# A change to a kernel

A Trainium2 kernel in raw Bass. Each change is traced through the code before it is run; then its result is given, and at the end why.

## The inputs

From the reference program:

~~~python
D_MODEL = 1024
BATCH = 1
SEQ = 512
DEPTH = 1
LRU_WIDTH = 1024
LRU_BLOCKS = 16
LRU_BLOCK_W = LRU_WIDTH // LRU_BLOCKS
CONV_WIDTH = 4
LRU_C = 8.0
HEAD_DIM = 64
N_Q_HEADS = 16
N_KV_HEADS = 4
Q_PER_KV = N_Q_HEADS // N_KV_HEADS
ATTN_WIDTH = N_Q_HEADS * HEAD_DIM
KV_WIDTH = N_KV_HEADS * HEAD_DIM
WINDOW = 128
BLOCK = 128
ROPE_THETA = 10000.0
D_FF = 2816
MACARON_SCALE = 0.5
NORM_EPS = 1e-6
MASK_VALUE = -1e30
IN_WIDTH = 2 * LRU_WIDTH + ATTN_WIDTH + 2 * KV_WIDTH + 2 * D_MODEL
IN_SPLITS = (
    LRU_WIDTH,
    2 * LRU_WIDTH,
    2 * LRU_WIDTH + ATTN_WIDTH,
    2 * LRU_WIDTH + ATTN_WIDTH + KV_WIDTH,
    2 * LRU_WIDTH + ATTN_WIDTH + 2 * KV_WIDTH,
    2 * LRU_WIDTH + ATTN_WIDTH + 2 * KV_WIDTH + D_MODEL,
)
DEPTH_2 = 2
GRID_W = 64
CTX_LEN = 256
N_EVEN = (DEPTH_2 + 1) // 2
N_ODD = DEPTH_2 // 2
EPS = 1e-6
FOURIER_GROUPS = 4
FOURIER_GROUP_DIM = 128
FOURIER_WIDTH = FOURIER_GROUPS * FOURIER_GROUP_DIM
CONV_GROUPS = 4
CONV_WIDTH_2 = 512
CONV_K = 3
def setup_inputs(seed=0):
    out = dict(first_inputs(seed))
    for name, value in second_inputs(seed + 1).items():
        if name != "x":
            out[name + "_2"] = value
    return out
def setup_inputs(seed=0):
    import zlib
    import numpy as np
    out = dict(_drawn_inputs(seed))
    spreads = {}
    factors = {'lru_b_a': 8.0,
     'lru_b_x': 8.0,
     'attn_sinks': 4.373,
     'ffn2_post_g': 2.977,
     'ctx_2': 4.66,
     'b_mod_2': 4.467,
     'norm_mix_g_2': 6.726,
     'norm_ffn_g_2': 35.295,
     'q_norm_g_2': 64.0,
     'k_norm_g_2': 64.0,
     'sink_logit_2': 8.0,
     'b_router_g_2': 64.0,
     'b_router_e_2': 64.0}
    for name, (base, spread) in spreads.items():
        noise = np.random.default_rng([zlib.crc32(name.encode()), seed]).standard_normal(out[name].shape)
        drawn = base * np.exp(spread * noise) if base else spread * noise
        out[name] = __import__('jax').numpy.asarray(drawn.astype(out[name].dtype))
    for name, factor in factors.items():
        out[name] = (out[name] * factor).astype(out[name].dtype)
    return out
~~~

## The kernel

This version passes the check below. Parts that the changes do not touch are left out, as marked.

~~~python
from contextlib import ExitStack
import numpy as np
import concourse.bass as bass
from concourse import mybir
F32 = mybir.dt.float32
F32R = mybir.dt.float32r
I32 = mybir.dt.int32
U32 = mybir.dt.uint32
ACT = mybir.ActivationFunctionType
ALU = mybir.AluOpType
AX = mybir.AxisListType
P = 128
D = 1024
KT = D // P
S = 512
C = 256
SC = S + C
# ... lines 18 to 23 left out
NE = 32
NG = 4
EF = 512
MB = 64
NBMAX = -(-2 * SC // MB) + NE
TABW = NBMAX + 1
# ... lines 30 to 37 left out
XBR, QT, KV, VT, GA, GATE, GL, PL, PA, OUT1 = 0, 8, 16, 18, 20, 28, 36, 44, 52, 60
# ... lines 39 to 61 left out
    rounds, loads, plan, at = 1, 0, {}, {"w": 0, "d": 0}
# ... lines 63 to 72 left out
CONSTS = [("ident", 128), ("ones", 128), ("swap1", 128), ("swap2", 128), ("headsum", 128), ("before", 128),
          ("mask1", 256), ("mask2", 384), ("eps", 1), ("half", 1), ("gdesc", NG), ("edesc", NE), ("head", 4 * P), ("of_head", 32), ("tri_lt", NE), ("tri_le", NE), ("count", max(TABW, MB)), ("spread", MB), ("tok", 2 * TT), ("thr", 16)]
DFT = [("cs_d", 2 * P), ("c_ctx", 2 * C), ("s_ctx", 2 * C), ("c_lat", 4 * S), ("s_lat", 4 * S)]
def offsets(fields):
    at, out = 0, {}
# ... lines 78 to 84 left out
def program(nc, d):
    ctx = ExitStack()
    with ctx:
        def sb(name, shape, dt=F32):
            return ctx.enter_context(nc.sbuf_tensor(name, shape, dt))
        def sem(name):
            return ctx.enter_context(nc.semaphore(name))
# ... lines 92 to 102 left out
        w_low = [sb(f"w_low{s}", [P, SLOT], F32R) for s in range(2)]
        u_split = sb("u_split", [P, KT * SC], F32R)
        u_high = u_split[:, 0:KT * S].rearrange("p (k t) -> p k t", k=KT)
        u_low = sb("u_low", [P, KT, S], F32R)
        w_high = sb("w_high", [P, 2, PIECE], F32R)
        act_high = sb("act_high", [P, FT, S], F32R)
        act_low = sb("act_low", [P, FT, S], F32R)
        sb("big_rest", [P, BIG - 2 * FT * S])
        tabs_split = sb("tabs_split", [P, 4, S], F32R)
        cxt = cxt_s[:, :].rearrange("p (k t) -> p k t", k=KT)
        lat = sb("lat", [P, KT, S])
        vecs = sb("vecs", [P, VEC_N])
        consts = sb("consts", [P, CONST_N])
        mod = sb("mod", [P, 2, 6, KT, 2])
        amod = sb("amod", [P, 2, 2, 2, KT])
        half_g = sb("half_g", [P, 2, KT])
        lam8 = sb("lam8", [P, 8, KT])
        small = sb("small", [P, 96])
        rs = sb("rs", [P, SC])
        tmp = sb("tmp", [P, 4, S])
# ... lines 123 to 184 left out
        ac = part(24 * SC, [TT, 2 * P])
        u2_low = u_split[:, :].rearrange("p (k t) -> p k t", k=KT)
        y_at = 16 * SC - FT * S
        y_low = flat[1][:, y_at:y_at + KT * SC].rearrange("p (k t) -> p k t", k=KT)
        u2_high = y_low
        y_high = flat[0][:, 0:KT * SC].rearrange("p (k t) -> p k t", k=KT)
        ring_at = 24 * SC - FT * S, FT * S - PIECE
        assert TT * 2 * P >= PIECE and 24 * SC + TT * 2 * P + DFT_AT["c_lat"][0] <= FT * S + ring_at[1]
        even_ring = [flat[1][:, a:a + PIECE] for a in ring_at]
        ffn_ring = [w_high[:, h, :] for h in range(2)]
        dft = part(24 * SC + TT * 2 * P, [DFT_AT["c_lat"][0]])
        csd = dft[:, 0:2 * P]
        c_ctx = dft[:, 2 * P:2 * P + 2 * C].rearrange("p (l t) -> p l t", l=2)
        s_ctx = dft[:, 2 * P + 2 * C:2 * P + 4 * C].rearrange("p (l t) -> p l t", l=2)
        c_lat = ar_f[:, 0:4 * S].rearrange("p (l t) -> p l t", l=4)
        s_lat = tmp[:, :, :]
        sq_out = part(m0_at + 2 * D, [KT, S])
        assert att2 <= FT * S and KT * SC <= ring_at[0]
        h_high, h_low = flat[1][:, 0:KT * SC].rearrange("p (k t) -> p k t", k=KT), u2_low
        wslot = [part(2048 * c, [2048]) for c in range(6)]
        wside = [v[:, 0:2048] for v in slot] + [ar_f[:, c * 2048:(c + 1) * 2048] for c in range(2)] + \
            [v[:, :, :].rearrange("p a t -> p (a t)") for v in (tabs, tmp)]
        m0 = 6 * 2048
        xg = part(m0, [D])
        xT = part(m0 + D, [KT, MB])
        hsil = part(m0 + D + EF, [EF])
        hmul = part(m0 + 2 * D, [EF])
        hT = part(m0 + 2 * D + EF, [EF // P, MB])
        ysb = part(m0 + 2 * D + EF + 256, [D])
        scal = part(m0 + 3 * D + 256 + EF, [12, TT])
        third_at = m0 + 3 * D + 256 + EF + 12 * TT
        wthird = [ar_u[:, c * 2048:(c + 1) * 2048] for c in (0, 2, 1)] + [part(third_at + c * 2048, [2048]) for c in range(3)]
        wsets = [wslot, wside, wthird]
        rotated = 10
        assert m0 == m0_at
        yrows = [[part((2 * t + x) * D, [D]) for x in range(2)] for t in range(TT)]
        row_bufs = [xg] + [part(third_at + n * D, [D]) for n in range(2)] + [part(m0 + D, [D])]
        rt = third_at + 2 * D
        lg = part(rt, [TT, ROUTE])
        lgT = part(m0 + D, [SC])
        ge = part(rt + 216, [TT, NG])
        gsel = part(rt + 240, [TT, NG])
        ecand = part(rt + 264, [TT, NE])
        elog = part(rt + 456, [TT, NE])
        oh = [part(rt + 648 + 192 * n, [TT, NE]) for n in range(2)]
        choices = part(rt + 648, [2, TT, NE])
        both = part(rt + 1032, [TT, NE])
        picked = part(rt + 1032, [2, TT, NE])
        rank = part(rt + 1224, [TT, NE])
        over = part(rt + 1416, [TT, NE])
        wr = part(rt + 1608, [KT, ROUTE])
        nbb = part(rt + 1968, [P])
        cmpb = part(rt + 2096, [TABW + 1])
        col = part(rt + 2096 + TABW + 1, [8])
        pos_f = part(rt + 2200, [2, 2, TT])
        place = part(rt + 2200 + 4 * TT, [2, TT])
        at_place = part(m0 + D, [2 * TT, P])
        in_block = part(m0 + D + 2 * TT * P, [2 * TT, TABW])
        used, tab_f = (part(rt + 2200 + 6 * TT + TABW * n, [TABW]) for n in range(2))
        tab_u = sb("tab_u", [P, TABW], U32)
        out_u = sb("out_u", [P, TABW], U32)
        idx_u = sb("idx_u", [P, 1], U32)
        put_u = sb("put_u", [P, 1], U32)
        exp_i = sb("exp_i", [1, TABW + 2], I32)
        two_banks = [ctx.enter_context(nc.psum_tensor(f"bank{2 * i}_{2 * i + 1}", [P, 1024], F32)) for i in range(2)]
        bank = [two_banks[i // 2][:, (i % 2) * 512:(i % 2 + 1) * 512] for i in range(4)]
        bank += [ctx.enter_context(nc.psum_tensor(f"bank{i}", [P, 512], F32)) for i in range(4, 8)]
        loaded, vecs_loaded, x_loaded = sem("loaded"), sem("vecs_loaded"), [sem(f"x_loaded{n}") for n in range(4)]
        small_loaded, dft_loaded = sem("small_loaded"), sem("dft_loaded")
        wload = [sem(f"wload{s}") for s in range(2)]
        full = [sem(f"full{j}") for j in range(4)]
        free = [sem(f"free{j}") for j in range(4)]
        phase_done = sem("phase_done")
        mod_load = [sem(f"mod_load{h}") for h in range(2)]
        mod_done, crow_loaded, crow_ready, tabs_loaded = (sem(n) for n in ("mod_done", "crow_loaded", "crow_ready", "tabs_loaded"))
        an_ready, lat_ready, vh_ready, v_ready = (sem(n) for n in ("an_ready", "lat_ready", "vh_ready", "v_ready"))
        sqk_ready, pair_ready, pair_summed = (sem(n) for n in ("sqk_ready", "pair_ready", "pair_summed"))
        sqd_ready, acc_ready = (sem(n) for n in ("sqd_ready", "acc_ready"))
        silu_ready, scaled_ready = sem("silu_ready"), sem("scaled_ready")
        sq_ready, ssum_ready, std_ready, u_ready = (sem(n) for n in ("sq_ready", "ssum_ready", "std_ready", "u_ready"))
        cond_ready, cxt_loaded, csq_ready = sem("cond_ready"), sem("cxt_loaded"), sem("csq_ready")
        wh_ready, wh_used, wl_ready = sem("wh_ready"), sem("wh_used"), sem("wl_ready")
        mh_ready, mu_ready, mx_ready = (sem(n) for n in ("mh_ready", "mu_ready", "mx_ready"))
        un_ready, ah_ready, act_ready = (sem(n) for n in ("un_ready", "ah_ready", "act_ready"))
        xc_ready, roped = sem("xc_ready"), sem("roped")
        lin_full, lin_free = sem("lin_full"), sem("lin_free")
        gx_ready, decay_ready, msq_ready, mult_ready = (sem(n) for n in ("gx_ready", "decay_ready", "msq_ready", "mult_ready"))
        rcol_full, rcol_ready = sem("rcol_full"), sem("rcol_ready")
        gate_ready = sem("gate_ready")
        rope_full, rope_free = sem("rope_full"), sem("rope_free")
        qsq_ready, qsum_full, qstd_ready, qn_ready = (sem(n) for n in ("qsq_ready", "qsum_full", "qstd_ready", "qn_ready"))
        qrec_ready, qspread_full = sem("qrec_ready"), sem("qspread_full")
        s_full, s_evac, max_ready = (sem(n) for n in ("s_full", "s_evac", "max_ready"))
        exp_ready, t_full, t_evac = (sem(n) for n in ("exp_ready", "t_full", "t_evac"))
        rec_ready, rec_full, rec_copied, o_full, o_evac = (sem(n) for n in ("rec_ready", "rec_full", "rec_copied", "o_full", "o_evac"))
        ac_full, ac_ready, dft_full = (sem(n) for n in ("ac_full", "ac_ready", "dft_full"))
        mrg_ready = sem("mrg_ready")
        routing = {n: sem(n) for n in ("lg_full", "lg_copied", "exps_in", "exps", "routed", "route_sums", "expert", "table",
                                       "xt_tr", "xt_cp", "xt_out", "y_last", "got0", "got1", "sum_ready", "sum_tr", "sum_read")}
        moe = [routing | {n: sem(f"{n}_{l}") for n in
                          ("gathered", "xt_full", "xt_ready", "gate_full",
                           "up_full", "sg_ready", "h_ready", "htp_full", "ht_ready", "y_ready", "y_written",
                           "w2_done")} for l in range(2)]
        mload = [[sem(f"mload{g}_{l}") for g in range(3)] for l in range(2)]
        sload = [[sem(f"sload{g}_{l}") for g in range(3)] for l in range(2)]
        tload = [sem(f"tload{g}") for g in range(3)]
        mdone = [[sem(f"mdone{c}_{l}") for c in range(2)] for l in range(2)]
        stored = sem("stored")
        block = ctx.enter_context(nc.Block())
        TILES_OF = [TT, LT]
        GROUP = (0, 1, 0, 1, 2, 2)
        def loads(l, b, g):
            if b % 3 == 0:
                return mload[l][g], 32 * (b // 3 + 2)
            if b % 3 == 1:
                return sload[l][g], 32 * (b // 3 + 2)
            return tload[g], 32 * ((rotated // 3) * l + b // 3 + 1)
        ROUTED = "onehot", "nblk", "cmp"
        ROUTE_SUMS = "logits", "counts", "ranks", "starts", "exp_row", "tab_full"
        def routed(l, step):
            return (len(ROUTED) + 2 * TT) * l + ROUTED.index(step) + 1
        def placed(l, n):
            return (len(ROUTED) + 2 * TT) * l + len(ROUTED) + n
        def route_sum(l, step):
            return len(ROUTE_SUMS) * l + ROUTE_SUMS.index(step) + 1
        EARLY_ROWS = 4
        class Phase:
            def __init__(self, eng):
                self.eng, self.n = eng, 0
            def end(self):
                self.n += 1
                self.eng.drain().then_inc(phase_done, 1)
                self.eng.wait_ge(phase_done, 4 * self.n)
        UNITS = 4 * KT
        Y_ORDER = [0, 4, 5, 1, 6, 7, 2, 3]
        R_EO, L_EO, W_EO = plan["even_out"][0], plan["even_out"][1], PIECES_BEFORE["even_out"]
        HALVES = [slice(h * PIECE, (h + 1) * PIECE) for h in range(2)]
        def in_ring(p):
            return flat[0][:, FT * S - (4 - p) * PIECE:FT * S - (3 - p) * PIECE] if p in (2, 3) else even_ring[p % 2]
        R_EI, L_EI, W_EI = plan["even_in"][0], plan["even_in"][1], PIECES_BEFORE["even_in"]
        STREAMS = (0, 0, S), (1, S, C)
        def out_ring(p):
            return hx[:, 0:PIECE] if p == 0 else even_ring[p % 2]
        def unit(second, U):
            n, kv, i = U // 8, U // 4 % 2, U % 4
            lo, hi = max(n - 1, 0), (min(n + 1, LT - 1) if second else n) + 1
            return 4 * kv + i, n, kv, lo, hi, (lo - n + 1) * P, hi - lo + (2 if second else 0)
        def turned(second, U, g=0):
            return (UNITS if second else 0) + sum(-(-2 * unit(second, u)[6] // 4) for u in range(U)) + g
        HEAD_TILES = [kt2[:, x, a:b] for x in range(2) for a, b in ((0, S), (S, SC))] + [qt2[:, x, :] for x in range(KT)]
        ROTATED = [0, 2] + list(range(4, 4 + KT))
        NORMS = f[0:8, 4:7, :]
        R_QKV, L_QKV, W_QKV = plan["qkv"][0], plan["qkv"][1], PIECES_BEFORE["qkv"]
        SQ_DONE = 2 * KT
        def width(T):
            return HEAD_TILES[T].shape[1]
        def qkv_ring(p):
            return flat[1][:, KT * SC + p % 4 * PIECE:KT * SC + (p % 4 + 1) * PIECE]
        def ffn_piece(q):
            if q < 4 * GU_ROUNDS:
                j = q % 4
                return j // 2, slice((j % 2) * PIECE, (j % 2 + 1) * PIECE), q % 4
            T, p = divmod(q - 4 * GU_ROUNDS, DOWN_PIECES)
            return T % 2, slice(p * PIECE, min((p + 1) * PIECE, SLOT)), q % 4
        def ring_of(p):
            return p if p < 4 else p % 2
        def piece_at(p):
            return p % 4 // 2, slice((p % 2) * PIECE, (p % 2 + 1) * PIECE)
        R_MIX, W_MIX = plan["mixer"][0], PIECES_BEFORE["mixer"]
        ATT_STEPS = 3 * (UNITS + 3)
# ... lines 355 to 366 left out
        def _(sp):
# ... lines 368 to 373 left out
            def stream(name, its, first=0):
                r0, l0, c0 = plan[name]
                with sp.Fori(first, its) as i:
                    for s in range(2):
                        sp.wait_ge(full[2 * s + 1], r0 + i)
                        sp.dma_start(slot[s][:, 0:CHUNK],
                                     d["w"][bass.ds(c0 + 2 * i + s, 1)].rearrange("a p n -> (a p) n")).then_inc(wload[s], 16)
            def stream_down(name):
                r0, l0, c0 = plan[name]
                with sp.Fori(0, 2) as i:
                    for t in range(4):
# ... lines 385 to 389 left out
                        sp.dma_start(slot[s][:, :],
                                     d["wd"][bass.ds(c0 + 4 * i + t, 1)].rearrange("a p n -> (a p) n")).then_inc(wload[s], 16)
            def stream_paired(name, its):
                r0, l0, c0 = plan[name]
                with sp.Fori(0, its) as i:
                    for s in range(2):
# ... lines 396 to 398 left out
                        sp.dma_start(slot[s][:, 0:CHUNK],
                                     d["w"][bass.ds(c0 + 2 * i + s, 1)].rearrange("a p n -> (a p) n")).then_inc(wload[s], 16)
            def stream_experts(l):
# ... lines 402 to 406 left out
                def load(c, e, n=0, wanted=None):
                    dst = wsets[n][c].rearrange("p (k f) -> p k f", k=4 if c < 4 else 2)
                    src = (w1, w3, w2)[c // 2][bass.ds(e + l * NE, 1), c % 2].rearrange("e p k f -> (e p) k f")
                    sp.dma_start(dst, src, cond=wanted).then_inc((mload[l], sload[l], tload)[n][GROUP[c]], 16)
                def block_of(b, done, n=0):
                    e = sp.value_load(exp_i[0:1, bass.ds(b, 1)], min_val=0, max_val=NE - 1)
# ... lines 413 to 438 left out
                last = sp.value_load(exp_i[0:1, TABW:TABW + 1], min_val=15, max_val=NBMAX - 1)
                pairs = sp.value_load(exp_i[0:1, TABW + 1:TABW + 2], min_val=2, max_val=NBMAX // 2 - rotated // 2)
# ... lines 441 to 458 left out
                for b in range(3, rotated):
                    block_of(b, b - 2, b % 3)
                block_of(rotated, rotated - 2, 1)
                block_of(rotated + 1, rotated, 0)
                with sp.Fori(1, pairs) as i:
                    block_of(2 * i + rotated, 2 * i + rotated - 1, 1)
                    block_of(2 * i + rotated + 1, 2 * i + rotated, 0)
                with sp.Fori(2 * pairs + rotated, last + 1) as b:
                    block_of(b, b, 1)
                sp.wait_ge(q["gate_full"], last + 1)
# ... lines 469 to 482 left out
            for t in range(LT):
                sp.wait_ge(moe[1]["sum_read"], TT + t + 1)
                sp.dma_start(d["out"][:, :, t * P:(t + 1) * P], lat[:, :, t * P:(t + 1) * P]).then_inc(stored, 16)
            sp.wait_ge(stored, 16 * LT)
        @block.tensor
        def _(pe):
            phase = Phase(pe)
            norms = [0]
            def split_products(out, piece, low, high, ready, first, last, free_piece=True, low_ready=None):
                n = len(high)
                for k in range(n):
                    if ready:
                        ready(k)
# ... lines 496 to 501 left out
                for k in range(n):
                    mm = nc.tensor.matmul(out, piece[1][k], high[k], start=False, stop=(last and k == n - 1))
# ... lines 504 to 512 left out
            def opening(J, r0, w0, piece):
# ... lines 514 to 518 left out
                for k in range(KT):
                    pe.wait_ge(v_ready, KT * J + k + 1)
                    last = k == KT - 1
                    for j in range(3):
# ... lines 523 to 525 left out
                        if last:
                            mm.then_inc(wh_used, 1)
                        if j < 2:
                            mm = nc.tensor.matmul(bank[j][:, :], wl[k], uh[k], start=False, stop=last)
                            if last:
# ... lines 531 to 539 left out
            def gate_up(n, J):
# ... lines 541 to 552 left out
                with pe.Fori(1, GU_ROUNDS) as i:
                    for j in range(4):
                        tile(j, w0 + j + 1 + i * 4, r0 + i)
            def split_round(name, i, w0, parts, ready, rings=ffn_ring, js=range(4)):
                r0, _, _ = plan[name]
                for j in js:
# ... lines 559 to 562 left out
                    split_products(bank[j][:, :], piece, *parts[j], ready[j], True, True).then_inc(full[j], 1)
            def split_dense(name, its, w0, parts, ready, rings=ffn_ring):
                with pe.Fori(0, its) as i:
                    split_round(name, i, w0, parts, ready, rings)
            def down(n):
                r0, _, _ = plan[f"down{n}"]
                w0 = PIECES_BEFORE[n]
                with pe.Fori(0, 2) as i:
# ... lines 571 to 589 left out
            def both_opening(w0, r0, ring, high, low0):
# ... lines 591 to 593 left out
                for k in range(KT):
                    pe.wait_ge(mu_ready, low0 + k + 1)
                    at, first, last = slice(k * P, (k + 1) * P), k == 0, k == KT - 1
                    for h in range(2):
# ... lines 598 to 600 left out
                        if last:
                            mm.then_inc(wh_used, 1)
                        for st, a, n in STREAMS:
                            mm = nc.tensor.matmul(bank[2 * h + st][:, 0:n], w_low[0][:, HALVES[h]][:, at], high[:, k, a:a + n],
                                                  start=False, stop=last)
                            if last:
# ... lines 607 to 692 left out
            def moe_layer(l):
# ... lines 694 to 705 left out
                def rows(t):
# ... lines 707 to 711 left out
                for t in range(EARLY_ROWS):
                    rows(t)
# ... lines 714 to 718 left out
                nc.tensor.matmul(bank[3][:, 0:nt * NE], const("before"), flat_both, start=True, stop=False)
# ... lines 720 to 727 left out
                for t in range(EARLY_ROWS, nt):
                    rows(t)
# ... lines 730 to 736 left out
                lo, hi = slice(0, MB), slice(MB, 2 * MB)
                def spread_x(b, part, fetched):
                    pe.wait_ge(q["gathered"], 16 * fetched)
                    nc.tensor.matmul(bank[2][:, 0:MB], xg[part, 0:D:KT], ident[part, part], start=True, stop=True)
                    for k in range(1, KT):
                        tr = nc.tensor.transpose(bank[2][:, k * MB:(k + 1) * MB], xg[part, k:D:KT], ident[part, part])
# ... lines 743 to 763 left out
                def out(b, held, first=False):
                    w, landed = held
                    pe.wait_ge(q["ht_ready"], b + 1)
                    if not first:
                        pe.wait_ge(q["y_ready"], b)
# ... lines 769 to 776 left out
                def spread_h(b):
                    pe.wait_ge(q["h_ready"], b + 1)
                    nc.tensor.matmul(bank[6][:, 0:MB], hmul[hi, 0:EF:EF // P], ident[hi, hi], start=True, stop=True)
                    for k in range(1, EF // P):
                        tr = nc.tensor.transpose(bank[6][:, k * MB:(k + 1) * MB], hmul[hi, k:EF:EF // P], ident[hi, hi])
                    tr.then_inc(q["htp_full"], 1)
                pe.wait_ge(q["expert"], l + 1)
                last = pe.value_load(exp_i[0:1, TABW:TABW + 1], min_val=15, max_val=NBMAX - 1)
                pairs = pe.value_load(exp_i[0:1, TABW + 1:TABW + 2], min_val=2, max_val=NBMAX // 2 - rotated // 2)
# ... lines 786 to 791 left out
                for b in range(rotated):
                    block(b, rotating(b), (hi, lo)[b % 2], (b + 1) // 2 + 1, b == 0)
                with pe.Fori(0, pairs) as i:
                    block(2 * i + rotated, in_side(i + 5), hi, i + rotated // 2 + 1)
                    block(2 * i + rotated + 1, in_main(i + 6), lo, i + rotated // 2 + 2)
                with pe.Fori(pairs + rotated // 2, last + 1 - pairs - rotated // 2) as n:
                    block(n + pairs + rotated // 2, in_side(n), lo, n + 2)
# ... lines 799 to 850 left out
            def mixer_tile(t, lo, hi, ready=None):
# ... lines 852 to 855 left out
                for n in range(2 * KT):
# ... lines 857 to 859 left out
                    if ready and n % 2 == 0:
                        ready(n // 2)
# ... lines 862 to 931 left out
            with pe.Fori(1, 4) as i:
# ... lines 933 to 1098 left out
        def _(act):
            phase = Phase(act)
            norms = [0]
            def squares(src, u, a=0, last=True, after=None):
                for k in range(KT):
# ... lines 1104 to 1106 left out
                    if last:
# ... lines 1108 to 1118 left out
            def junction(J, g, high_of, ready, from_x=False):
                for k in range(KT):
# ... lines 1121 to 1124 left out
                    nc.scalar.activation(high_of(k), lat[:, k, :], ACT.Copy, scale=g[:, k:k + 1]).then_inc(ready, 1)
# ... lines 1126 to 1236 left out
            def att_rows(second, G):
                N = (UNITS // 4 if second else 0) + G
                act.wait_ge(rec_full, 2 * N + 1)
                nc.scalar.activation(rec_rows, bank[7][0:8, 0:P], ACT.Copy).then_inc(rec_copied, 1)
            def att_spread(second, G):
                N = (UNITS // 4 if second else 0) + G
                act.wait_ge(rec_full, 2 * N + 2)
                if N:
                    act.wait_ge(o_evac, N)
                nc.scalar.activation((rec2 if second else rec1).rearrange("p i q -> p (i q)"), bank[7][:, :], ACT.Copy).then_inc(rec_copied, 1)
            def moe_layer(l):
                q, nt = moe[l], TILES_OF[l]
                act.dma_start(wr, d["wr"][l]).then_inc(small_loaded, 16)
                shifts(l, 1, 8 + 2 * l, nt == TT)
                act.wait_ge(q["lg_full"], l + 1)
                i = nc.scalar.activation(lgT[0:ROUTE, 0:S], bank[2][0:ROUTE, :], ACT.Copy)
                if nt == TT:
                    i = nc.scalar.activation(lgT[0:ROUTE, S:SC], bank[3][0:ROUTE, 0:C], ACT.Copy)
                i.then_inc(q["lg_copied"], 1)
                act.wait_ge(q["exps_in"], 2 * l + 1)
                nc.scalar.activation(ge[:, 0:nt, :], ge[:, 0:nt, :], ACT.Exp).then_inc(q["exps"], 1)
                def rows(t):
                    row = row_bufs[t % len(row_bufs)]
                    act.wait_ge(q["xt_tr"], TT * l + t + 1)
                    if t > 0 and t % len(row_bufs) == 0:
                        act.wait_ge(q["xt_out"], 16 * (TT * l + t))
                    nc.scalar.activation(row[:, 0:512], bank[0][:, :], ACT.Copy)
                    nc.scalar.activation(row[:, 512:D], bank[1][:, :], ACT.Copy).then_inc(q["xt_cp"], 1)
                    act.wait_ge(q["xt_cp"], TT * l + t + 1)
                    act.dma_start(d["rows"][l][t * P:(t + 1) * P, :], row).then_inc(q["xt_out"], 16)
                for t in range(EARLY_ROWS):
                    rows(t)
                act.wait_ge(q["exps_in"], 2 * l + 2)
                nc.scalar.activation(scal[:, 5, 0:nt], scal[:, 4, 0:nt], ACT.Exp).then_inc(q["exps"], 1)
                for t in range(EARLY_ROWS, nt):
                    rows(t)
                def silu(b, first=False):
                    act.wait_ge(q["gate_full"], b + 1)
                    if not first:
                        act.wait_ge(q["h_ready"], b)
                    nc.scalar.activation(hsil[MB:2 * MB, :], bank[0][0:MB, :], ACT.Silu).then_inc(q["sg_ready"], 1)
                def copy_y(b, rows, written=None):
                    act.wait_ge(q["w2_done"], b + 1)
                    if written is not None:
                        act.wait_ge(q["y_written"], 16 * written)
                    nc.scalar.activation(ysb[rows, 0:EF], bank[4][0:MB, :], ACT.Copy)
                    nc.scalar.activation(ysb[rows, EF:D], bank[4][MB:2 * MB, :], ACT.Copy).then_inc(q["y_ready"], 1)
                lo, hi = slice(0, MB), slice(MB, 2 * MB)
                act.wait_ge(q["expert"], l + 1)
                last = act.value_load(exp_i[0:1, TABW:TABW + 1], min_val=15, max_val=NBMAX - 1)
                pairs = act.value_load(exp_i[0:1, TABW + 1:TABW + 2], min_val=2, max_val=NBMAX // 2 - rotated // 2)
                for b in range(rotated):
                    silu(b, b == 0)
                    copy_y(b, (lo, hi)[b % 2], b // 2 if b > 0 and b % 2 == 0 else None)
                with act.Fori(0, pairs) as i:
                    silu(2 * i + rotated)
                    copy_y(2 * i + rotated, lo, i + rotated // 2)
                    silu(2 * i + rotated + 1)
                    copy_y(2 * i + rotated + 1, hi)
# ... lines 1296 to 1302 stand in the diff
                        act.wait_ge(q[f"got{t % 2}"], 32 * ((TT * l + t) // 2))
                    for x in range(2):
                        rows_of = d["yb"][l][x * SC + t * P:x * SC + t * P + P, :]
                        act.dma_start(yrows[t][x], rows_of).then_inc(q[f"got{t % 2}"], 16)
                if l == 0:
                    for p in range(4):
                        qkv_high(p)
                    for t in range(nt):
                        act.wait_ge(q["sum_read"], t + 1)
                        src = lat[:, :, t * P:(t + 1) * P] if t < LT else cxt[:, :, (t - LT) * P:(t - LT + 1) * P]
                        nc.scalar.activation(u2[:, :, t * P:(t + 1) * P], src, ACT.Square).then_inc(sq_ready, 1)
                phase.end()
            halves = [slice(h * PIECE, (h + 1) * PIECE) for h in range(2)]
            def mixer_high(p):
                s, at = piece_at(p)
                used = p - 3 if p < 6 else p - 1
                high(s, at, ring_of(p), 16 * (plan["mixer"][1] + p // 4 + 1), W_MIX + used, hi_ring, lows=True)
            def mixer_first():
                for p in range(2):
                    mixer_high(p)
            act.wait_ge(vecs_loaded, 16)
            ffn(1, 0, "ffn1_pre_g", 0, mixer_first)
            act.wait_ge(mod_done, len(MOD_OF[1]))
            act.dma_start(tabs[:, 0:2, :], d["rope"][:, 0:2, :]).then_inc(tabs_loaded, 16)
            for p in (2, 3):
                mixer_high(p)
            junction(1, vec("mix_pre_g"), lambda k: u_high[:, k, :], vh_ready)
            std()
            ba, bx = vec("lru_b_a"), vec("lru_b_x")
            def raw(x):
                act.wait_ge(full[x % 4], done(QT + x))
                nc.scalar.activation(qk1[:, x, :], bank[x % 4][:, :], ACT.Copy).then_inc(free[x % 4], 1)
            def values(t):
                if t == VT:
                    act.wait_ge(rcol_ready, 1)
                act.wait_ge(full[t % 4], done(t))
                for at in range(2):
                    n = 2 * (t - VT) + at
                    x = nc.scalar.activation(v1[:, n, :], bank[t % 4][:, at * C:(at + 1) * C], ACT.Copy, scale=rs_col[:, n:n + 1])
                x.then_inc(free[t % 4], 1)
            def lru_gates(t):
                act.wait_ge(lin_full, t + 1)
                if t > 3:
                    act.wait_ge(gx_ready, t - 3)
                nc.scalar.activation(gr[:, t, :], bank[4][:, :], ACT.Sigmoid, bias=ba[:, t:t + 1])
                nc.scalar.activation(gi[:, t % 4, :], bank[5][:, :], ACT.Sigmoid, bias=bx[:, t:t + 1]).then_inc(lin_free, 1)
            def decays(first, last):
                for t in range(first, last):
                    nc.scalar.activation(xbr[:, t, 0:S], gr[:, t, :], ACT.Exp, scale=lam8[:, 1, t:t + 1])
                act.drain()
                for t in range(first, last):
                    if t > 3:
                        act.wait_ge(msq_ready, t - 3)
                    nc.scalar.activation(gr[:, t, :], gr[:, t, :], ACT.Tanh, scale=lam8[:, 0, t:t + 1])
                    nc.scalar.activation(tmp[:, t % 4, :], xbr[:, t, 0:S], ACT.Square).then_inc(decay_ready, 1)
            def roots():
                for t in range(KT):
                    act.wait_ge(msq_ready, t + 1)
                    nc.scalar.activation(gr[:, t, :], gr[:, t, :], ACT.Sqrt).then_inc(mult_ready, 1)
# ... lines 1362 to 1452 left out
            squares(cxt[:, :, :], u2, S, last=False)
# ... lines 1454 to 1466 left out
            def even_chunk(c, i=0, more=True):
                s = c % 2
                for h in range(2):
# ... lines 1470 to 1472 left out
                    for st, a, n in STREAMS:
                        j = 2 * h + st
                        act.wait_ge(full[j], R_EI + 1 + c + i * 2)
                        nc.scalar.activation(pt[:, bass.ds(4 * i + 2 * c + h, 1), a:a + n].rearrange("p a t -> p (a t)"), bank[j][:, 0:n],
# ... lines 1477 to 1479 left out
            with act.Fori(1, 3) as i:
# ... lines 1481 to 1586 left out
        def _(dve):
# ... lines 1588 to 1807 left out
            def moe_layer(l):
# ... lines 1809 to 1867 left out
                nthr = -(-2 * SC // 2 // MB)
# ... lines 1869 to 1881 left out
                nc.vector.tensor_scalar(ovi, ovi, MB.bit_length() - 1, None, ALU.logical_shift_right)
# ... lines 1883 to 1891 left out
                nc.vector.scalar_tensor_tensor(elv, start, float(MB), rkv, ALU.mult, ALU.add)
# ... lines 1893 to 1901 left out
                nc.vector.scalar_tensor_tensor(place[:, :, 0:nt], blk, -float(MB), row, ALU.mult, ALU.add)
# ... lines 1903 to 1906 left out
                for t in range(nt):
                    for x in range(2):
                        nc.vector.tensor_scalar(in_block[:, 2 * t + x, :], const("count")[:, 0:TABW], pos_f[:, 1, x, t:t + 1],
                                                const("tok")[:, x * TT + t:x * TT + t + 1], ALU.is_equal, ALU.mult)
                        nc.vector.tensor_scalar(at_place[:, 2 * t + x, :].rearrange("p (n r) -> p n r", n=2),
                                                const("spread").unsqueeze(1).to_broadcast([P, 2, MB]), place[:, x, t:t + 1], None,
# ... lines 1913 to 1916 left out
                nc.vector.tensor_scalar(exp_i[0:1, TABW + 1:TABW + 2], bank[7][0:1, TABW:TABW + 1], -1.0 - rotated, None, ALU.add)
# ... lines 1918 to 1926 left out
                nc.vector.tensor_tensor(tab_u[0:MB, :], used[0:MB, :], tab_f[0:MB, :], ALU.add)
                nc.vector.tensor_tensor(tab_u[MB:P, 0:TABW - 1], used[MB:P, 1:TABW], tab_f[MB:P, 1:TABW], ALU.add)
                nc.vector.tensor_scalar(out_u[0:MB, :], used[0:MB, :], 0.0, None, ALU.add)
                nc.vector.tensor_scalar(out_u[MB:P, 0:TABW - 1], used[MB:P, 1:TABW], 0.0, None, ALU.add)
# ... lines 1931 to 1934 left out
                def mul(b, first=False):
# ... lines 1936 to 1939 left out
                    nc.vector.tensor_tensor(hmul[MB:2 * MB, :], hsil[MB:2 * MB, :], bank[0][MB:2 * MB, :], ALU.mult).then_inc(q["h_ready"], 1)
                def copy_h(b):
                    dve.wait_ge(q["htp_full"], b + 1)
                    nc.vector.tensor_copy(hT, bank[6][:, 0:EF // P * MB]).then_inc(q["ht_ready"], 1)
                dve.wait_ge(q["expert"], l + 1)
                last = dve.value_load(exp_i[0:1, TABW:TABW + 1], min_val=2, max_val=NBMAX - 1)
# ... lines 1946 to 1952 left out
                with dve.Fori(2, last + 1) as b:
# ... lines 1954 to 2216 left out
            head_normed(9)
            rope(8)
            head_normed(10)
            head_normed(11)
            rope(9)
            rope(10)
            nc.vector.tensor_scalar(minus_sinks, vec("sinks2"), -1.0, None, ALU.mult)
            dve.drain()
            for U in range(UNITS + 10):
                if U > 10 and U % 4 == 3:
                    att_outputs(True, U // 4 - 2)
                if U < UNITS:
                    att_stats(True, U)
                if U == 0:
                    rope(11)
                if UNITS <= U < UNITS + 2:
                    wo_low(2 * (U - UNITS))
                    wo_low(2 * (U - UNITS) + 1)
                if U > 0 and U % 4 == 0 and U <= UNITS:
                    att_recips(True, U // 4 - 1)
                if U > 12 and U % 4 == 1:
                    att2_split(U // 4 - 3)
            for T in range(KT):
                dve.wait_ge(full[T % 4], R_WO + T // 4 + 1)
                nc.vector.scalar_tensor_tensor(lat[:, T, :], bank[T % 4][:, :], mod[:, 1, 2, T, 0:1], lat[:, T, :], ALU.mult,
                                               ALU.add).then_inc(free[T % 4], 1)
                if T % 2 and T < 4:
                    wo_low(T + 3)
                    wo_low(T + 4)
                if 1 < T:
                    dve.wait_ge(sq_ready, SQ_DONE + TT + T)
                    if T > 2:
                        dve.drain()
                    x = nc.vector.tensor_tensor(sq_out[:, 0, :], sq_out[:, 0, :], sq_out[:, T - 1, :], ALU.add)
            x.then_inc(acc_ready, 1)
            mod_norm(1, 1, False)
            moe_layer(1)
        @block.gpsimd
        def _(pool):
            phase = Phase(pool)
            def moe_layer(l):
                q, nt = moe[l], TILES_OF[l]
                pool.wait_ge(q["table"], l + 1)
                pool.wait_ge(q["xt_out"], 16 * (TT * l + nt))
                def gather_rows(rows, places):
                    pool.indirect_dma_start(out=rows, out_offset=None, in_=d["rows"][l],
                                            in_offset=bass.IndirectOffsetOnAxis(ap=places, axis=0),
                                            bounds_check=SC - 1, oob_is_err=False).then_inc(q["gathered"], 16)
                def gather_pair(m):
                    if m > 0:
                        pool.wait_ge(q["xt_full"], 2 * m)
                    gather_rows(xg, tab_u[:, 2 * m:2 * m + 1])
                def gather_next(b):
                    pool.wait_ge(q["xt_full"], b)
                    nc.gpsimd.tensor_copy(idx_u[:, :], tab_u[:, bass.ds(b, 1)])
                    pool.drain()
                    gather_rows(xg, idx_u[:, :])
                def gather(b):
                    pool.wait_ge(q["xt_full"], b)
# ... lines 2276 to 2317 stand in the diff
                pool.wait_ge(wh_ready, count)
                nc.gpsimd.tensor_tensor(w_low[s][:, at], slot[s][:, at], rings[ring][:, 0:at.stop - at.start].bitcast(F32),
                                        ALU.subtract).then_inc(wl_ready, 1)
            def mod_loads(n):
                first = 0 if n == 1 else len(MOD_OF[1])
                for m in range(first, first + len(MOD_OF[n])):
                    if m > 1:
                        pool.wait_ge(mod_done, m - 1)
                    pool.dma_start(mslot[m % 2], d["wm"][(MOD_OF[1] + MOD_OF[2])[m] // 2]).then_inc(mod_load[m % 2], 16)
            halves = [slice(h * PIECE, (h + 1) * PIECE) for h in range(2)]
            pool.wait_ge(x_loaded[3], 16)
            mod_loads(1)
            pool.wait_ge(full[(PA - 1) % 4], done(PA - 1))
            mod_loads(2)
            for h in range(2):
                low(0, halves[h], h, W_EI + 5 + h, even_ring)
            with pool.Fori(1, 3) as i:
                for c in range(2):
                    for h in range(2):
                        low(1 - c, halves[h], h, W_EI + 2 * c + h + 3 + i * 4, even_ring)
            for h in range(2):
                low(1, halves[h], h, W_EI + 15 + h, even_ring)
            phase.end()
            for p in range(KT):
                pool.wait_ge(wh_ready, W_EO + p + 1)
                s, at = p // 2 % 2, HALVES[p % 2]
                nc.gpsimd.tensor_tensor(w_low[s][:, at], slot[s][:, at], out_ring(p).bitcast(F32), ALU.subtract).then_inc(wl_ready, 1)
            moe_layer(0)
            moe_layer(1)
def tiles(w):
    n = w.shape[1] // P
    t = w.reshape(KT, P, n, P).transpose(2, 1, 0, 3).reshape(n // 2, 2, P, KT * P)
    return t.transpose(0, 2, 1, 3).reshape(n // 2, P, CHUNK)
def moving(w):
    return w.reshape(KT, P, C).transpose(1, 0, 2).reshape(1, P, CHUNK)
def columns(v):
    return np.ascontiguousarray(v).reshape(-1, P).T
def fields(named, spec):
    return np.ascontiguousarray(np.concatenate([named[n].reshape(P, w) for n, w in spec], 1))
def rope_table(pos, freqs):
    ang = pos.astype(np.float32)[:, None] * freqs.astype(np.float32)[None, :]
    return np.cos(ang), np.sin(ang)
def constants():
    p = np.arange(P)
    out = {"ident": np.eye(P), "ones": np.ones((P, P)), "headsum": p[:, None] // HD == p[None, :] // HD,
           "swap1": p[:, None] == (p ^ (HD // 2))[None, :], "swap2": p[:, None] == (p ^ (HD // 4))[None, :],
           "before": p[:, None] < p[None, :]}
    i, s1, s2 = p[:, None], np.arange(2 * P)[None, :], np.arange(3 * P)[None, :]
    out["mask1"] = np.where((P + i - s1 >= 0) & (P + i - s1 < P), 0.0, NEG)
    out["mask2"] = np.where(np.abs(s2 - P - i) <= P, 0.0, NEG)
    out["eps"] = np.full((P, 1), EPS)
    out["half"] = p[:, None] // MB
    out["head"] = p[:, None, None] == 2 * np.arange(4)[:, None] + p // HD
    out["of_head"] = 2 * np.arange(4)[:, None] + (p // HD)[:, None, None] == np.arange(8)[None, :]
    out["gdesc"] = np.tile(np.arange(NG, 0, -1), (P, 1))
    out["edesc"] = np.tile(np.arange(NE, 0, -1), (P, 1))
    e = np.arange(NE)
    out["tri_lt"], out["tri_le"] = np.tile(e[:, None] < e, (P // NE, 1)), np.tile(e[:, None] <= e, (P // NE, 1))
    at = np.arange(MB)
    out["spread"] = np.tile(at // 4 + 16 * (at % 4), (P, 1))
    out["count"] = np.tile(np.arange(max(TABW, MB)), (P, 1))
    place = np.arange(2)[:, None] * SC + P * np.arange(TT)
    out["tok"] = 1 + p[:, None] + place.reshape(1, -1)
    out["thr"] = np.tile(MB * np.arange(16), (P, 1))
# ... lines 2382 to 2392 left out
def fourier():
# ... lines 2394 to 2396 left out
    def rows(m):
        return m.reshape(-1, P, m.shape[1]).transpose(1, 0, 2).reshape(P, -1)
    (cd, sd), (cc, sc), (cl, sl) = pair(P), pair(C), pair(S)
    out = {"cs_d": np.concatenate([cd, sd], 1), "c_ctx": rows(cc), "s_ctx": rows(-sc), "c_lat": rows(cl), "s_lat": rows(-sl)}
    return fields({k: v.astype(np.float32) for k, v in out.items()}, DFT)
def kernel(**inputs):
# ... lines 2403 to 2444 left out
    d["rows"] = [nc.dram_tensor(f"rows{l}", (t, D), F32, kind="Internal").ap() for l, t in enumerate((SC, S))]
# ... lines 2446 to 2450 left out
~~~

## The check

Each version is built for the chip and then run in the instruction-level simulator with its race detector on. The run must end, and the outputs must be finite and agree with the reference within bounds. A version can fail by a data race, a semaphore race, a deadlock, NaN or inf, wrong values, a read of memory that it has not written, or a refusal by the build. The simulator fills memory that was never written with NaN and refuses most reads of bytes that still belong to an earlier tile.

## Change 1, to the kernel above

~~~diff
--- before.py
+++ after.py
@@ -1296,7 +1296,7 @@
                 with act.Fori(pairs + rotated // 2, last + 1 - pairs - rotated // 2) as n:
                     silu(n + pairs + rotated // 2)
                     copy_y(n + pairs + rotated // 2, lo, n)
-                act.wait_ge(q["y_last"], l + 1)
+                act.wait_ge(q["y_last"], 16 * (l + 1))
                 phase.end()
                 for t in range(nt):
                     if t > 1:
@@ -2276,42 +2276,39 @@
                     nc.gpsimd.tensor_copy(idx_u[0:MB, :], tab_u[0:MB, bass.ds(b, 1)])
                     pool.drain()
                     gather_rows(xg[0:MB, :], idx_u[0:MB, :])
-                def scatter_rows(rows, places):
+                def scatter_rows(rows, places, written="y_written"):
                     pool.indirect_dma_start(out=d["yb"][l], out_offset=bass.IndirectOffsetOnAxis(ap=places, axis=0), in_=rows,
-                                            in_offset=None, bounds_check=2 * SC - 1, oob_is_err=False).then_inc(q["y_written"], 16)
+                                            in_offset=None, bounds_check=2 * SC - 1, oob_is_err=False).then_inc(q[written], 16)
                 def scatter_pair(m):
                     if m > 0:
                         pool.wait_ge(q["y_written"], 16 * m)
                     pool.wait_ge(q["y_ready"], 2 * m + 2)
                     scatter_rows(ysb, out_u[:, 2 * m:2 * m + 1])
-                def scatter_next(b, m):
+                def scatter_next(at, ready, m):
                     pool.wait_ge(q["y_written"], 16 * m)
-                    pool.wait_ge(q["y_ready"], b + 2)
-                    nc.gpsimd.tensor_copy(put_u[:, :], out_u[:, bass.ds(b, 1)])
+                    nc.gpsimd.tensor_copy(put_u[:, :], out_u[:, bass.ds(at, 1)])
+                    pool.wait_ge(q["y_ready"], ready)
                     pool.drain()
                     scatter_rows(ysb, put_u[:, :])
-                def scatter(b, at, m):
-                    pool.wait_ge(q["y_written"], 16 * m)
-                    pool.wait_ge(q["y_ready"], b + 1)
-                    nc.gpsimd.tensor_copy(put_u[0:MB, :], out_u[0:MB, bass.ds(at, 1)])
-                    pool.drain()
-                    scatter_rows(ysb[0:MB, :], put_u[0:MB, :])
                 gather_pair(0)
                 pool.wait_ge(q["expert"], l + 1)
                 last = pool.value_load(exp_i[0:1, TABW:TABW + 1], min_val=15, max_val=NBMAX - 1)
                 pairs = pool.value_load(exp_i[0:1, TABW + 1:TABW + 2], min_val=2, max_val=NBMAX // 2 - rotated // 2)
                 for m in range(1, rotated // 2 + 1):
                     gather_pair(m)
-                    scatter_pair(m - 1)
-                with pool.Fori(0, pairs) as i:
-                    gather_next(2 * i + rotated + 2)
-                    scatter_next(2 * i + rotated, i + rotated // 2)
-                with pool.Fori(pairs + rotated // 2, last + 1 - pairs - rotated // 2) as n:
-                    at = nc.s_assert_within(n + pairs + rotated // 2, 14, NBMAX - 1)
-                    gather(at + 1)
-                    scatter(n + pairs + rotated // 2, at, n)
-                    pool.wait_ge(q["y_written"], 16 * n + 16)
-                pool.drain().then_inc(q["y_last"], 1)
+                    if m < rotated // 2:
+                        scatter_pair(m - 1)
+                with pool.Fori(rotated // 2 - 1, pairs + rotated // 2 - 1) as m:
+                    scatter_next(2 * m, 2 * m + 2, m)
+                    gather_next(2 * m + 4)
+                with pool.Fori(pairs + rotated // 2 - 1, last + 1 - pairs - rotated // 2 - 1) as m:
+                    b = m + pairs + rotated // 2 + 1
+                    gather(nc.s_assert_within(b + 1, 15, NBMAX))
+                    scatter_next(nc.s_assert_within(2 * m, 12, NBMAX - 2), b, m)
+                nc.gpsimd.tensor_copy(put_u[0:MB, :], out_u[0:MB, bass.ds(last, 1)])
+                pool.wait_ge(q["y_ready"], last + 1)
+                pool.drain()
+                scatter_rows(ysb[0:MB, :], put_u[0:MB, :], "y_last")
                 phase.end()
                 phase.end()
             def low(s, at, ring, count, rings=ffn_ring):
~~~

### Trace

1. The diff, hunk by hunk.
   - ACT waits for `y_last` at `16 * (l + 1)` instead of `l + 1`.
   - `scatter_rows` gains a semaphore name, so a scatter can increment `y_last`.
   - `scatter_next` takes the column, the `y_ready` value and m. Its copy of `out_u` to `put_u` moves ahead of the `y_ready` wait. The 64-row `scatter` goes.
   - The rotated part issues scatter pairs 0 to 3 only. The pair loop runs m from 4 and scatters before it gathers. The tail gathers first, then scatters 128 rows at column `2 * m`.
   - The wait `16 * n + 16` and the drain that incremented `y_last` go. After the loop come a copy to `put_u[0:MB]`, a wait for `y_ready`, a drain and a 64-row scatter that increments `y_last`.

2. Sizes. SC = 768 and MB = 64 give NBMAX = 24 + 32 = 56 and TABW = 57. `rotated` is 10. `last` lies in 15..55 and `pairs` in 2..23. The line `-1.0 - rotated` starts the value of `pairs`, but the remaining lines are left out. The old bound of 14 on `at`, which is 2·2+10, together with `last` of at least 15, fits pairs = (last − 10) // 2. The tail then holds one or two single blocks. A longer tail would not fit column `2 * m`, which advances by 2 while blocks advance by 1. The unseen lines decide this, and the bounds support the short tail.

3. Do pair scatters meet the right blocks? Trips m=1..5 gather pairs 1..5 and scatter pairs 0..3. Loop m=4: `y_written` 64, column 8, `y_ready` 10, then gather column 12 after `xt_full` 12. A middle trip m=6: `y_written` 96, column 12, `y_ready` 14, gather 16. Last m=pairs+3: column 2·pairs+6, gather 2·pairs+10. This is the old sequence: scatter 8, gather 12, scatter 10, gather 14. It closes.

4. Tail with pairs=3, last=16. The range is 7 to 8, one trip. m=7 gives b=16: gather column 17 after `xt_full` 17, then scatter column 14 after `y_written` 112 and `y_ready` 16. That is pair 14/15. The final scatter is column 16 after `y_ready` 17. All blocks are covered.

5. Tail with pairs=2, last=15. The range is 6 to 8. m=6 gives b=14: gather 15, scatter column 12 (pair 12/13) after `y_ready` 14. m=7 gives b=15: gather 16, scatter column 14 after `y_ready` 15, which is block 14 in the low half. The high half of `ysb` still holds block 13. Does this leave wrong rows?
   - `out_u[MB:P, 0:TABW - 1]` comes from `used[MB:P, 1:TABW]`, so the high half of column 14 names block 15's rows.
   - The last scatter writes those rows again from column 15. Both halves are built from `spread` broadcast to two copies, so the row lists agree.
   - Order: ACT's `copy_y(15, lo, 8)` waits for `y_written` 128, which is all eight earlier scatters. Its `y_ready` 16 then releases the last scatter. The stale rows land first and are finite, so the values end right.

6. Can the moved gather make a cycle? With pairs=2, gather 15 needs `xt_full` 15, the spread of block 14, for which gather 14 was issued in the pair loop. ACT's `copy_y(12, lo, 6)` needs six scatters, columns 0 to 10, already issued; `copy_y(13, hi)` has no `y_written` wait. `copy_y(14, lo, 7)` needs scatter column 12, issued after gather 15 without needing block 14's output. The gather total is 6+2+2=10, and PE's last `n + 2` is 8+2=10. The printed waits show no cycle.

7. Bounds. `2 * m` is at least 12 and, by step 2, at most last−1=54. Column b+1 is at most 56 of 57. High-half column 56 of `out_u`, never written, is not read. `bass.ds(last, 1)` is at most 55. These accesses fit.

8. `y_last` now receives 16 from one DMA per layer: 16, then 32. ACT waits for the full counts, and the phase end separates the layers. By ACT's last `copy_y`, the earlier scatters have landed, so the reads of `yb` follow all writes. The printed waits show no mixed increments. Another waiter in left-out lines cannot be excluded.

9. Is `put_u` free each time it is overwritten? In `scatter_next` the line `pool.wait_ge(q["y_written"], 16 * m)` still precedes the copy, so the prior scatter using those offsets has completed. Moving the `y_ready` wait later does no harm there, because `out_u` is ready and a drain still precedes the DMA.

10. The final copy is different. With pairs=2, last=15, trip m=7 ends in `scatter_rows(ysb, put_u[:, :])`. The very next Pool instruction is `nc.gpsimd.tensor_copy(put_u[0:MB, :], out_u[0:MB, bass.ds(last, 1)])`. No wait for `y_written` 128 stands between. `y_ready` at last+1 would imply that completion through ACT, but it is waited for after the copy.

11. Does Pool program order close it? The scatter takes its row offsets from `put_u`, while the copy replaces partitions 0 to 63. The Trainium skill's GPSIMD reference says consecutive Pool instructions are no barrier between Q7 cores: each core starts the next as it finishes its share. Its DMA page has a pair of Q7 cores generate the descriptors, so the cores owning partitions 32 to 63 may run the copy meanwhile. Completion of the DMA is known from `y_written`. The drain follows the copy, so it cannot protect the earlier reader. The same adjacency occurs in the one-trip tail of step 4. The access is therefore unordered for either parity of `last`.

12. Could another wait reach Pool first? The last trip's `y_written`, `y_ready` and `xt_full` waits all precede its own scatter. None covers it. The removed `16 * n + 16` wait was what covered the last scatter, and the new final block has no counterpart ahead of the copy.

13. Weighing. Coverage, progress, bounds and values close on the printed lines, subject to the short tail of step 2. The leading fault is the write to `put_u` against the preceding scatter's offset read. The forecast is a data race report. The remaining chance of a pass is that the offsets count as consumed in order on the Pool queue, so that nothing is reported.

Verdict before the run: it fails with a data race (chance of passing: 36 in 100).

### Result

The version failed with a data race.

~~~text
RaceCondition: Single-core race (core 0)
WRITE(put_u) without proper synchronization with prior op READ(put_u) that updates y_written_0 to 256, but this WRITE only waited on y_written_0 >= 240.
Prior Instruction I-15845 :  PL DMACopy out=[dt.float32@yb0_set:[[1024, 1536], [1, 1024]]] in=[dt.float32@big_set+15104:[[22560, 128], [1, 1024]], dt.uint32@put_u_set:[[1, 128], [1, 1]], R[Pool_val_1535_15843]] queue=qPoolDynamic mode=Copy oob_is_err=False cce_op=AluOpType.bypass single_packet=False ant_dge_precooked=False  update:S[y_written_0]+=16
Current Instruction I-15854 :  PL TensorCopy out=[dt.uint32@put_u_set:[[1, 64], [1, 1]]] in=[dt.uint32@out_u_set:R[Pool_tmp_15857][[57, 64], [1, 1]]] 
~~~

## Trying a fix

Step 10 found it: the `put_u` copy waits only for `y_written_0` 240, while the preceding scatter's completion brings 256. The repair here orders that completion before the copy. `y_ready` at `last + 1` does so through ACT's last `copy_y`, using an already printed wait.

~~~diff
--- before.py
+++ after.py
@@ -2306,6 +2306,6 @@
                     gather(nc.s_assert_within(b + 1, 15, NBMAX))
                     scatter_next(nc.s_assert_within(2 * m, 12, NBMAX - 2), b, m)
+                pool.wait_ge(q["y_ready"], last + 1)
                 nc.gpsimd.tensor_copy(put_u[0:MB, :], out_u[0:MB, bass.ds(last, 1)])
-                pool.wait_ge(q["y_ready"], last + 1)
                 pool.drain()
                 scatter_rows(ysb[0:MB, :], put_u[0:MB, :], "y_last")
~~~

ACT's last `copy_y` has n = last - pairs - 5, so it waits for `16 * n`, here 256, before its `y_ready` increment. The copy then follows the last pair scatter. Gathers already reuse `idx_u` through such a chain, by `xt_full`. No count changes, and ACT never needs the final scatter to reach `last + 1`. A second fault around `y_last` in left-out lines is the main remaining risk. Chance of passing: 88 in 100.

The patched version passed the check.

The pass confirms the cure: with `y_ready` at `last + 1` ahead of the copy, the checker accepts the chain through ACT (the patched version was not run on a chip). The final copy gives up its overlap with the wait, more than the fault required, since a `y_written` wait for all pair scatters would order it too. `scatter_next` keeps its early copy. The pass also covers the `y_last` counts.

## Why change 1 failed

The deciding rule, from the message, is that an overwrite of a DMA's offsets must be ordered after that DMA's completion. Before the change the tail's wait `16 * n + 16` and the waits in front of each copy into `put_u` supplied that order.

A chip could be harmed (inferred, not run): by the Trainium skill's GPSIMD page a Q7 core starts the next Pool instruction once its share of the last is done, so cores that build no descriptors may start the copy while descriptors are still being built, and rows could go to the wrong places.

The trace in hindsight. The forecast was right, and by the true cause. Steps 10 and 12 decided it, and they hold. The example count in step 10, `y_written` 128, was for pairs 2 and last 15. The run's count means that `last - pairs` was 21, which fits the short tail of step 2 with last 31 or 32. That short tail rested on left-out lines, and step 5's matching row lists rested partly on them. The doubt at the end, that offsets might count as consumed in queue order, is settled for the checker: they do not. The pass of the patched version reports no other fault in the tail or in the `y_last` count of 16 per layer.

To carry over. When a copy that overwrites the offsets of an indirect DMA is added, or is moved above a wait, check that some wait or explicit drain which implies the previous DMA's completion, directly or through another engine, still stands before the overwrite. Look especially at code that follows a loop and reuses the loop's buffer.
